# A change to a kernel

A Trainium2 kernel in raw Bass. Each change is traced through the code before it is run; then its result is given, and at the end why.

## The inputs

From the reference program:

~~~python
D_MODEL = 1024
BATCH = 1
SEQ = 256
DEPTH = 1
D_MIX = D_MODEL
ATT_WIDTH = D_MIX // 2
POOL_WIDTH = D_MIX - ATT_WIDTH
HEAD_DIM = 64
N_HEADS = ATT_WIDTH // HEAD_DIM
IDX_HEADS = 4
IDX_DIM = 64
IDX_ROPE_DIM = 32
INDEX_TOPK = 256
POOL_WINDOWS = (2, 4, 8, 16)
N_POOL_GROUPS = len(POOL_WINDOWS)
POOL_CH = POOL_WIDTH // N_POOL_GROUPS
D_FF = 2816
ROPE_THETA = 10000.0
NORM_EPS = 1e-6
Q_BLOCK = 128
IN_SPLITS = (ATT_WIDTH, ATT_WIDTH, ATT_WIDTH, IDX_HEADS * IDX_DIM, IDX_DIM, IDX_HEADS, POOL_WIDTH)
IN_COLS = sum(IN_SPLITS)
CHUNK = 128
A_WIDTH = D_MODEL
A_HEADS = 8
A_HEAD_DIM = A_WIDTH // A_HEADS
B_WIDTH = D_MODEL
B_GROUPS = 16
B_GROUP_DIM = B_WIDTH // B_GROUPS
CONV_WIDTH = 3
D_FF_2 = ((8 * D_MODEL // 3 + 127) // 128) * 128
N_IN = 2 * A_WIDTH + 3 * B_WIDTH + 2 * D_MODEL
EPS = 1e-6
_drawn_inputs = setup_inputs
def setup_inputs(seed=0):
    out = dict(first_inputs(seed))
    for name, value in second_inputs(seed + 1).items():
        if name != "x":
            out[name + "_2"] = value
    return out
def setup_inputs(seed=0):
    import zlib
    import numpy as np
    out = dict(_drawn_inputs(seed))
    spreads = {}
    factors = {'ffn1_norm': 2.995,
     'q_norm': 8.0,
     'k_norm': 8.0,
     'ffn2_norm': 6.077,
     'sgu_norm_2': 36.528,
     'sgu_b_2': 33.128,
     'ffn2_norm_2': 29.32,
     'pool_scale': 3.932,
     'ffn1_norm_2': 8.0,
     'mix_norm_2': 4.77}
    for name, (base, spread) in spreads.items():
        noise = np.random.default_rng([zlib.crc32(name.encode()), seed]).standard_normal(out[name].shape)
        drawn = base * np.exp(spread * noise) if base else spread * noise
        out[name] = __import__('jax').numpy.asarray(drawn.astype(out[name].dtype))
    for name, factor in factors.items():
        out[name] = (out[name] * factor).astype(out[name].dtype)
    return out
~~~

## The kernel

This version passes the check below. Parts that the changes do not touch are left out, as marked.

~~~python
from contextlib import ExitStack
import numpy as np
import concourse.bass as bass
from concourse import mybir
F32 = mybir.dt.float32
F32R = mybir.dt.float32r
BF16 = mybir.dt.bfloat16
ALU = mybir.AluOpType
ACT = mybir.ActivationFunctionType
AX = mybir.AxisListType
P = 128
D = 1024
S = 256
KC = D // P
TT = S // P
FF = 2816
FC = FF // P
HEADS, HD = 8, 64
ATT = HEADS * HD
PAIRS = ATT // P
IH, ID, IROT = 4, 64, 32
TOPK = 64
POOLS = (2, 4, 8, 16)
THETA = 10000.0
EPS = 1e-6
SGU_HEADS = 8
CONV = 3
BW = 1024
HALF = BW // 2
RING = 4
IDX_W = IH * ID + ID + IH
IDX_K = BW // IDX_W
IDX_B = -(-KC // IDX_K)
TOK_K = BW // 512
TOK_B = KC // TOK_K
FFN_B = 3 * FC
UP_B = 2 * FC
LEAD = 6
LOOPED = FC - LEAD
MIX1_B = 4 * TOK_B + IDX_B + KC
CONV_B, GATE_B = 3 * KC, 4 * KC
MIX2_B = 2 * TOK_B + CONV_B + KC + GATE_B + KC
START = np.cumsum([0, FFN_B, MIX1_B, FFN_B, FFN_B, MIX2_B, FFN_B]).tolist()
BLOCKS = START[-1]
X_NEW = np.cumsum([0, KC, 4, KC, KC, 4, KC]).tolist()
COLS = {"ffn1": 0, "mix": 8, "ffn2": 16, "ffn1_2": 24, "mix_2": 32, "ffn2_2": 40, "final": 48, "sgu": 56,
        "conv": 64, "pool": 88}
NCOLS = 92
PHASE_GAIN = ["ffn1", "mix", "ffn2", "ffn1_2", "mix_2", "ffn2_2", "final"]
C_COS, C_SIN, C_ICOS, C_ISIN, C_ID, C_BAND = 0, 128, 256, 288, 320, 448
NCONST = 448 + 2 * 4 * 256
UNSEL, NEG, MASKED = -3.0e38, -2.0e38, -1.0e30
def build(nc, stream, x_in, cols_in, rows_in, const_in, sgu_w_in, pool_w_in, out):
    ctx = ExitStack()
    with ctx:
        def sb(name, shape, dt=F32):
            return ctx.enter_context(nc.sbuf_tensor(name, shape, dt))
        def sem(name):
            return ctx.enter_context(nc.semaphore(name))
# ... lines 60 to 65 left out
        x_sq = sb("x_sq", [P, KC, S])
# ... lines 67 to 82 left out
        end_ms, end_root, end_nt, end_r = (end_tile[:, n, :] for n in range(4))
        tmp = sb("tmp", [P, 4, S])
        sum_s, gate_s, up_s, silu = tmp[:, 0:2, :], tmp[:, 0, :], tmp[:, 1, :], tmp[:, 2, :]
        low_s = sb("low_s", [P, 2, S])
        hid_b = sb("hid_b", [P, 2, S])
        y_b = sb("y_b", [P, 2, S])
        wide = sb("wide", [P, 3 * KC, 2, S], F32R)
        hid_hl, mix_hl, ya_hl, yb_hl = wide[:, 0:FC], wide[:, 0:KC], wide[:, KC:2 * KC], wide[:, 2 * KC:3 * KC]
        hid_hi, hid_lo = hid_hl[:, :, 0, :], hid_hl[:, :, 1, :]
# ... lines 92 to 94 left out
        q_tok = sb("q_tok", [P, 2 * TT, ATT])
        qk_a = sb("qk_a", [P, 2 * TT, ATT])
        qk_b = x_sq[:].rearrange("p (a b) s -> p a (b s)", b=2)
        v_tok = sb("v_tok", [P, TT, D])
        u_tok = v_tok[:, :, ATT:2 * ATT]
        qk_ss = sb("qk_ss", [P, 2 * TT * HEADS])
        qk_ms = sb("qk_ms", [P, 2 * TT * HEADS])
        qk_root = sb("qk_root", [P, 2 * TT * HEADS])
# ... lines 103 to 109 left out
            "p (a t h d) -> p a t h d", a=4, t=TT, h=IH + 2)
        qiT = sb("qiT", [P, 2, S])
        kiT = sb("kiT", [P, S])
        rel = x_sq[:].rearrange("p (t h) s -> p t h s", t=TT)
        score = sb("score", [P, TT, S])
        work = sb("work", [P, TT, S])
        top8 = sb("top8", [P, TT, 8])
        bias = sb("bias", [P, TT, S])
        qT = q_tok[:, 0:2, :].rearrange("p a (b s) -> p (a b) s", b=2)
# ... lines 119 to 133 left out
        pair = [ctx.enter_context(nc.psum_tensor(f"pair{i}", [P, 2, 512], F32)) for i in range(4)]
        bank = [pair[i // 2][:, i % 2, :] for i in range(8)]
        ident = const[:, C_ID:C_ID + P]
        def acc(m):
            return bank[m // 2][:, (m % 2) * S:(m % 2 + 1) * S]
# ... lines 139 to 176 left out
        q_copied = sem("q_copied")
        qk_sq = sem("qk_sq")
        qk_ms_done = sem("qk_ms_done")
        qk_root_done = sem("qk_root_done")
        qk_normed = sem("qk_normed")
        qk_cos = sem("qk_cos")
        qk_sin = sem("qk_sin")
# ... lines 184 to 189 left out
        u_copied = sem("u_copied")
        idx_dots = sem("idx_dots")
        rel_done = sem("rel_done")
        score_sum = sem("score_sum")
        score_done = sem("score_done")
        top_found = sem("top_found")
        top_taken = sem("top_taken")
        score_masked = sem("score_masked")
        sel_done = sem("sel_done")
        bias_done = sem("bias_done")
        pool_mean = sem("pool_mean")
# ... lines 201 to 243 left out
        def _(sp):
# ... lines 245 to 261 left out
            for c in range(4):
                sp.wait_ge(out_ready, c + 1)
                sp.dma_start(out[:, 2 * c:2 * c + 2, :], x_sq[:, 2 * c:2 * c + 2, :]).then_inc(stored, 16)
            sp.wait_ge(stored, 64)
        @block.gpsimd
        def _(pool):
            nc.gpsimd.memset(zeros[:], 0.0).then_inc(filled, 1)
            nc.gpsimd.memset(ones[:], 1.0).then_inc(filled, 1)
            nc.gpsimd.memset(conv_in[:], 0.0).then_inc(filled, 1)
            def add_squares(p):
                for k in range(1, KC):
                    pool.wait_ge(x_sq_done, KC * p + k + 1)
                    if k > 1:
                        pool.wait_ge(x_sq_added, (KC - 1) * p + k - 1)
                    nc.gpsimd.tensor_tensor(x_sq[:, 0, :], x_sq[:, 0, :], x_sq[:, k, :], ALU.add).then_inc(x_sq_added, 1)
            def hidden_lo(e):
                for f in range(FC):
                    pool.wait_ge(hid_hi_done, FC * e + f + 1)
                    nc.gpsimd.tensor_tensor(hid_lo[:, f, :], hid_b[:, f % 2, :], hid_hi[:, f, :].bitcast(F32),
                                            ALU.subtract).then_inc(hid_split, 1)
            add_squares(0)
            pool.dma_start(const[:], const_in).then_inc(const_loaded, 16)
            pool.dma_start(rows[:], rows_in).then_inc(rows_loaded, 16)
            pool.dma_start(pool_w[:], pool_w_in).then_inc(pool_loaded, 16)
            pool.dma_start(sgu_w[:], sgu_w_in).then_inc(sgu_loaded, 16)
            pool.wait_ge(const_loaded, 16)
            pool.wait_ge(rows_loaded, 16)
            cos = const[:, C_COS:C_COS + P].rearrange("p (t d) -> p t d", t=TT)
            sin = const[:, C_SIN:C_SIN + P].rearrange("p (t d) -> p t d", t=TT)
# ... lines 291 to 295 left out
                    nc.gpsimd.tensor_tensor(rope_s[:, a, t, 0:h], gain[:, h:HD], sin[:, t, 0:h], ALU.mult)
                    last = nc.gpsimd.tensor_tensor(rope_s[:, a, t, h:HD], gain[:, 0:h], sin[:, t, h:HD], ALU.mult)
                    last.then_inc(tables_made, 1)
            hidden_lo(0)
            add_squares(1)
            pool.wait_ge(tables_made, 4)
            def heads_of(tile):
                return tile.rearrange("p (h d) -> p h d", d=HD)
            def cosine_terms(a):
                for t in range(TT):
                    nc.gpsimd.tensor_tensor(heads_of(qk_a[:, 2 * a + t, :]), heads_of(q_tok[:, 2 * a + t, :]),
                                            rope_c[:, a, t, :].unsqueeze(1).to_broadcast([P, HEADS, HD]),
                                            ALU.mult).then_inc(qk_cos, 1)
            def sine_terms(a):
                for t in range(TT):
                    src, dst = heads_of(q_tok[:, 2 * a + t, :]), heads_of(qk_b[:, 2 * a + t, :])
                    for lo, hi in ((0, h), (h, 0)):
                        nc.gpsimd.tensor_tensor(dst[:, :, lo:lo + h], src[:, :, hi:hi + h],
                                                rope_s[:, a, t, lo:lo + h].unsqueeze(1).to_broadcast([P, HEADS, h]),
                                                ALU.mult).then_inc(qk_sin, 1)
            def terms_together(a):
                pool.wait_ge(qk_sin, 4 * (a + 1))
                pool.wait_ge(qk_cos, 2 * (a + 1))
                for t in range(TT):
                    nc.gpsimd.tensor_tensor(qk_b[:, 2 * a + t, :], qk_b[:, 2 * a + t, :], qk_a[:, 2 * a + t, :],
                                            ALU.add).then_inc(qk_roped, 1)
            pool.wait_ge(qk_normed, 1)
            cosine_terms(0)
            for t in range(TT):
                n = (t + 1) * P
                pool.wait_ge(score_done, t + 1)
                nc.gpsimd.affine_select(out=work[:, t, 0:n], in_=score[:, t, 0:n], compare_op=ALU.is_ge, fill=NEG,
                                        base=t * P, pattern=[[-1, n]], channel_multiplier=1).then_inc(score_masked, 1)
            sine_terms(0)
            terms_together(0)
            pool.wait_ge(qk_normed, 2)
            cosine_terms(1)
            sine_terms(1)
            terms_together(1)
            for t in range(TT):
                n = (t + 1) * P
                pool.wait_ge(sel_done, t + 1)
                nc.gpsimd.affine_select(out=bias[:, t, 0:n], in_=score[:, t, 0:n], compare_op=ALU.is_ge, fill=MASKED,
                                        base=t * P, pattern=[[-1, n]], channel_multiplier=1).then_inc(bias_done, 1)
            add_squares(2)
            hidden_lo(1)
            add_squares(3)
            hidden_lo(2)
            add_squares(4)
            for m in range(KC):
                pool.wait_ge(u_gelu, m + 1)
                pool.wait_ge(sg_done, m + 1)
                nc.gpsimd.tensor_tensor(u_s[:, m, :], u_s[:, m, :], sg[:, m, :], ALU.mult).then_inc(ya_done, 1)
            add_squares(5)
            hidden_lo(3)
        @block.scalar
        def _(act):
            def split(n, i=0, per=0):
                if n >= BLOCKS:
                    return
                slot = n % RING
                act.wait_ge(arrived[slot], 16 * (n // RING + 1) + 16 * (per // RING) * i)
                if n >= RING:
                    act.wait_ge(w_used, n - RING + 1 + per * i)
                nc.scalar.activation(w_hi[:, slot, :], w_raw[:, slot, :], ACT.Copy).then_inc(w_hi_done, 1)
            def square(p, k):
                nc.scalar.activation(x_sq[:, k, :], x[:, k, :], ACT.Square).then_inc(x_sq_done, 1)
            def input_hi(p, k):
                g = COLS[PHASE_GAIN[p]] + k
                nc.scalar.activation(x_hi[:, k, :], x[:, k, :], ACT.Identity, scale=cols[:, g:g + 1]).then_inc(x_hi_done, 1)
            def gained(k):
                g = COLS["final"] + k
                nc.scalar.activation(x[:, k, :], x[:, k, :], ACT.Identity, scale=cols[:, g:g + 1]).then_inc(x_gained, 1)
# ... lines 369 to 383 left out
            def paired_input(p):
                for c in range(4):
                    act.wait_ge(x_new, X_NEW[p - 1] + c + 1)
                    input_hi(p, 2 * c)
                    input_hi(p, 2 * c + 1)
                    if 1 <= c < 3:
                        square(p, 2 * c - 2)
                        square(p, 2 * c - 1)
                split(START[p] + 2)
                for k in range(4, KC):
                    square(p, k)
            def rms_root(p):
                act.wait_ge(ms_done, p + 1)
                nc.scalar.activation(root[:], ms[:], ACT.Sqrt).then_inc(root_done, 1)
            def ffn(e, n0, p):
                for b in range(3, 8):
                    split(n0 + b)
                rms_root(p)
                def fetch(f, j, i=0):
                    act.wait_ge(w_used, n0 + 2 * f + 2 + 8 * i)
                    nc.scalar.activation(low_s[:], pair[j][:, :, S:2 * S], ACT.Copy).then_inc(low_copied, 1)
                def gate(f):
                    act.wait_ge(gate_scaled, FC * e + 1 + f)
                    nc.scalar.activation(silu, gate_s, ACT.Silu).then_inc(silu_done, 1)
                def hidden(f, i=0):
                    act.wait_ge(hid_done, FC * e + 1 + f + 4 * i)
                    nc.scalar.activation(hid_hi[:, bass.ds(4 * i + f, 1), :], hid_b[:, f % 2, :].unsqueeze(1),
                                         ACT.Copy).then_inc(hid_hi_done, 1)
                def step(f, i=0):
                    fetch(f - 2, f % 4, i)
                    hidden(f - 3, i)
                    split(n0 + 2 * f + 2, i, 8)
                    gate(4 * i + (f - 2))
                    split(n0 + 2 * f + 3, i, 8)
# ... lines 418 to 438 left out
                def output(m):
                    act.wait_ge(x_new, X_NEW[p] + m + 1)
                    if p < 5:
                        input_hi(p + 1, m)
                    square(p + 1, m)
                    if p == 5:
                        act.wait_ge(x_sq_done, KC * 6 + m + 1)
                        gained(m)
                if p == 5:
                    act.wait_ge(spare_set, 1)
                    nc.scalar.activation(spare[:], zeros[:, 0:1], ACT.Sqrt).then_inc(spare_set, 1)
                for b in range(1, FC):
                    split(n0 + UP_B + b + 3)
# ... lines 452 to 455 left out
            def attention_mixer(n0, p):
# ... lines 457 to 461 left out
                act.wait_ge(r_col_done, 1)
                def tokens_out(dst, src, used, done):
                    act.wait_ge(w_used, n0 + used)
                    for t in range(TT):
                        nc.scalar.activation(dst[t], src[t], ACT.Identity, scale=r_col[:, t:t + 1]).then_inc(done, 1)
                tokens_out([q_tok[:, 0, :], q_tok[:, 1, :]], [bank[4][:, :], bank[5][:, :]], 4, q_copied)
                split(n0 + 10)
                split(n0 + 11)
                tokens_out([q_tok[:, 2, :], q_tok[:, 3, :]], [bank[6][:, :], bank[7][:, :]], 8, q_copied)
                split(n0 + 12)
                split(n0 + 13)
                split(n0 + 14)
                act.wait_ge(w_used, n0 + 11)
                q_w = IH * ID
# ... lines 476 to 478 left out
                    nc.scalar.activation(idx_tok[:, t, q_w + ID:q_w + 2 * ID], src[:, q_w:q_w + ID], ACT.Identity, scale=r)
                    nc.scalar.activation(idx_w[:, t, :], src[:, q_w + ID:IDX_W], ACT.Identity,
                                         scale=r_col16[:, t:t + 1]).then_inc(idx_copied, 1)
                for a in range(2):
                    act.wait_ge(q_copied, 2 * a + 2)
                    nc.scalar.activation(qk_a[:, 2 * a:2 * a + 2, :], q_tok[:, 2 * a:2 * a + 2, :],
                                         ACT.Square).then_inc(qk_sq, 1)
                split(n0 + 15)
                split(n0 + 16)
                act.wait_ge(idx_T, 1)
                nc.scalar.activation(qiT[:].rearrange("p c s -> p (c s)"), bank[6][:, :], ACT.Copy).then_inc(idx_T_copied, 1)
                nc.scalar.activation(kiT[:], bank[7][:, 0:S], ACT.Copy).then_inc(idx_T_copied, 1)
                split(n0 + 17)
                act.wait_ge(qk_ms_done, 1)
                nc.scalar.activation(qk_root[:], qk_ms[:], ACT.Sqrt).then_inc(qk_root_done, 1)
                split(n0 + 18)
                tokens_out([u_tok[:, 0, :], u_tok[:, 1, :]], [bank[2][:, :], bank[3][:, :]], 15, u_copied)
                act.wait_ge(idx_dots, 1)
                for t in range(TT):
                    n = (t + 1) * P
                    for odd in range(2):
                        nc.scalar.activation(rel[:, t, odd::2, 0:n],
                                             bank[6 * t + odd][:, 0:2 * n].rearrange("p (h s) -> p h s", h=2),
                                             ACT.Relu).then_inc(rel_done, 1)
                split(n0 + 19)
                for g in range(4):
                    act.wait_ge(pool_mean, g // 2 + 1)
                    nc.scalar.activation(pool_in[:, g, :], bank[2 + g // 2][:, (g % 2) * S:(g % 2 + 1) * S],
# ... lines 507 to 548 left out
            def gated_mixer(n0, p):
# ... lines 550 to 563 left out
                for t in range(TT):
                    nc.scalar.activation(qk_a[:, 2 * t:2 * t + 2, :].rearrange("p a c -> p (a c)"), v_tok[:, t, :],
                                         ACT.Square, accum_out=v_ss[:, 0, t:t + 1]).then_inc(v_sq, 1)
                with act.Fori(0, 2) as i:
                    for j in range(4):
# ... lines 569 to 580 left out
                def u_act(m):
                    act.wait_ge(u_scaled, m + 1)
                    nc.scalar.activation(u_s[:, m, :], u_s[:, m, :], ACT.Gelu_apprx_tanh).then_inc(u_gelu, 1)
                def ya_part(m):
                    act.wait_ge(ya_done, m + 1)
                    nc.scalar.activation(ya_hi[:, m, :], u_s[:, m, :], ACT.Copy).then_inc(ya_hi_done, 1)
# ... lines 587 to 639 left out
        def _(dve):
            steps = [0]
            def step(ins):
                steps[0] += 1
                ins.then_inc(dve_step, 1)
                dve.wait_ge(dve_step, steps[0])
            def split(n, i=0, per=0):
                if n >= BLOCKS:
                    return
                slot = n % RING
                dve.wait_ge(w_hi_done, n + 1 + per * i)
                nc.vector.tensor_tensor(w_lo[:, slot, :], w_raw[:, slot, :], w_hi[:, slot, :].bitcast(F32),
                                        ALU.subtract).then_inc(w_split, 1)
            def input_lo(p, k):
                g = COLS[PHASE_GAIN[p]]
                dve.wait_ge(x_hi_done, 8 * p + k + 1)
                nc.vector.scalar_tensor_tensor(x_lo[:, k, :], x[:, k, :], cols[:, g + k:g + k + 1],
                                               x_hi[:, k, :].bitcast(F32), ALU.mult, ALU.subtract).then_inc(x_split, 1)
# ... lines 658 to 671 left out
            def inv_root(ms_ap, root_ap, nt, r):
                step(nc.vector.reciprocal(r, root_ap))
                step(nc.vector.scalar_tensor_tensor(nt, ms_ap, -0.5, r, ALU.mult, ALU.mult))
                step(nc.vector.tensor_tensor(nt, nt, r, ALU.mult))
                return nc.vector.scalar_tensor_tensor(r, nt, 1.5, r, ALU.add, ALU.mult)
            def mean_square(p):
                dve.wait_ge(sumsq_done, p + 1)
                nc.vector.tensor_scalar(ms[:], bank[STAT[p]][:, 0:S], 1.0 / D, EPS, ALU.mult, ALU.add).then_inc(ms_done, 1)
            def inverse_root(p):
                dve.wait_ge(root_done, p + 1)
                inv_root(ms[:], root[:], newton[:], rstd[:]).then_inc(rstd_done, 1)
                dve.wait_ge(rstd_done, p + 1)
            def rms(p):
                mean_square(p)
                inverse_root(p)
            def token_scales(n):
                dve.wait_ge(rT_done, n)
                for t in range(TT):
                    last = nc.vector.tensor_copy(r_col[:, t:t + 1], bank[2][:, t * P:t * P + 1])
                    step(last)
                nc.vector.tensor_scalar(r_col16[:], r_col[:], IH ** -0.5 * ID ** -0.5, None,
                                        ALU.mult).then_inc(r_col_done, 1)
            def ffn(e, n0, p):
# ... lines 695 to 698 left out
                inverse_root(p)
                def add(f, j, reused=True):
                    if reused:
                        dve.wait_ge(hid_done, FC * e + f)
                    dve.wait_ge(low_copied, FC * e + 1 + f)
                    nc.vector.tensor_tensor(sum_s, pair[j][:, :, 0:S], low_s[:], ALU.add).then_inc(parts_added, 1)
                    dve.wait_ge(parts_added, FC * e + 1 + f)
                    nc.vector.tensor_tensor(gate_s, gate_s, rstd[:], ALU.mult).then_inc(gate_scaled, 1)
                def product(f, slot, reused=True):
                    dve.wait_ge(silu_done, FC * e + 1 + f)
                    if reused:
                        dve.wait_ge(hid_split, FC * e + f - 1)
                    nc.vector.tensor_tensor(hid_b[:, slot, :], silu, up_s, ALU.mult).then_inc(hid_done, 1)
                def step(f, i=0):
                    add(4 * i + (f - 2), f % 4)
                    split(n0 + 2 * f + 2, i, 8)
                    product(4 * i + (f - 2), f % 2)
                    split(n0 + 2 * f + 3, i, 8)
# ... lines 717 to 733 left out
                def output(m):
                    if DOWN_ENDS[m]:
                        dve.wait_ge(w_used, n0 + UP_B + DOWN_LAST[m] + 1)
                    else:
                        dve.wait_ge(down_done, (KC - 2) * e + m + 1 - sum(DOWN_ENDS[:m]))
                    y_s = y_b[:, m % 2, :]
                    nc.vector.tensor_reduce(y_s, bank[m % 4].rearrange("p (a s) -> p s a", a=2), AX.X,
                                            ALU.add).then_inc(down_read, 1)
                    dve.wait_ge(down_read, KC * e + m + 1)
                    nc.vector.scalar_tensor_tensor(y_s, y_s, 0.5, rstd[:], ALU.mult, ALU.mult).then_inc(y_scaled, 1)
                    dve.wait_ge(y_scaled, KC * e + m + 1)
                    nc.vector.tensor_tensor(x[:, m, :], x[:, m, :], y_s, ALU.add).then_inc(x_new, 1)
                for b in range(1, FC):
                    split(n0 + UP_B + b + 3)
# ... lines 748 to 755 left out
            def attention_mixer(n0, p):
# ... lines 757 to 759 left out
                for b in range(6, 10):
                    split(n0 + b)
                token_scales(1)
                for b in range(10, 15):
                    split(n0 + b)
                dve.wait_ge(idx_copied, 2)
                heads = idx_tok[:].rearrange("p t (h d) -> p t h d", d=ID)
                h = IROT // 2
# ... lines 768 to 775 left out
                step(nc.vector.tensor_tensor(t4, x1, sin, ALU.mult))
                nc.vector.tensor_tensor(x1, t1, t2, ALU.subtract).then_inc(idx_roped, 1)
                nc.vector.tensor_tensor(x2, t3, t4, ALU.add).then_inc(idx_roped, 1)
                split(n0 + 15)
                split(n0 + 16)
                for a in range(2):
                    dve.wait_ge(qk_sq, a + 1)
                    step(nc.vector.tensor_reduce(qk_ss[:, 16 * a:16 * a + 16],
                                                 qk_a[:, 2 * a:2 * a + 2, :].rearrange("p t (h d) -> p (t h) d", d=HD),
                                                 AX.X, ALU.add))
                nc.vector.tensor_scalar(qk_ms[:], qk_ss[:], 1.0 / HD, EPS, ALU.mult, ALU.add).then_inc(qk_ms_done, 1)
                split(n0 + 17)
                dve.wait_ge(qk_root_done, 1)
                step(inv_root(qk_ms[:], qk_root[:], qk_nt[:], qk_r[:]))
                for a in range(2):
                    heads = q_tok[:, 2 * a:2 * a + 2, :].rearrange("p t (h d) -> p (t h) d", d=HD)
                    nc.vector.tensor_tensor(heads, heads, qk_r[:, 16 * a:16 * a + 16].unsqueeze(2).to_broadcast([P, 16, HD]),
                                            ALU.mult).then_inc(qk_normed, 1)
                for hd in range(IH):
                    for t in range(TT):
                        n = (t + 1) * P
                        dst, w = score[:, t, 0:n], idx_w[:, t, hd:hd + 1]
                        if hd == 0:
                            dve.wait_ge(rel_done, 2 * t + 2)
                            last = nc.vector.tensor_scalar(dst, rel[:, t, hd, 0:n], w, None, ALU.mult)
                        else:
                            dve.wait_ge(score_sum, TT * hd + t - 1)
                            last = nc.vector.scalar_tensor_tensor(dst, rel[:, t, hd, 0:n], w, dst, ALU.mult, ALU.add)
                        last.then_inc(score_done if hd == IH - 1 else score_sum, 1)
                split(n0 + 18)
                def top_round(r):
                    for t in range(TT):
                        if r:
                            dve.wait_ge(top_taken, TT * (r - 1) + t + 1)
                        else:
                            dve.wait_ge(score_masked, t + 1)
                        nc.vector.max(top8[:, t, :], work[:, t, 0:(t + 1) * P]).then_inc(top_found, 1)
                    for t in range(TT):
                        dve.wait_ge(top_found, TT * r + t + 1)
                        nc.vector.match_replace(work[:, t, 0:(t + 1) * P], top8[:, t, :], work[:, t, 0:(t + 1) * P],
                                                UNSEL).then_inc(top_taken, 1)
                for r in range(4):
                    top_round(r)
                split(n0 + 19)
                for g in range(4):
                    dve.wait_ge(mix_hi_done, 2 * (g // 2) + 2)
# ... lines 822 to 824 left out
                                                   mix_hi[:, PAIRS + g, :].bitcast(F32), ALU.mult,
                                                   ALU.subtract).then_inc(mix_split, 1)
                top_round(4)
                split(n0 + 20)
                top_round(5)
                top_round(6)
                split(n0 + 21)
                top_round(7)
                for t in range(TT):
                    dve.wait_ge(top_taken, TOPK // 8 * TT - 1 + t)
                    nc.vector.tensor_scalar(score[:, t, 0:(t + 1) * P], work[:, t, 0:(t + 1) * P], UNSEL, MASKED,
                                            ALU.not_equal, ALU.mult).then_inc(sel_done, 1)
                for b in range(22, 24):
                    split(n0 + b)
                dve.wait_ge(bias_done, 2)
                for s in range(1, HEADS + 4):
                    if s <= HEADS:
# ... lines 842 to 855 left out
                    if 2 <= s <= HEADS + 1:
# ... lines 857 to 859 left out
                        for t in range(TT):
                            n = (t + 1) * P
                            nc.vector.tensor_scalar(prob[:, hd % 2, t, 0:n], prob[:, hd % 2, t, 0:n],
                                                    rsum[:, hd, t:t + 1], None, ALU.mult).then_inc(prob_done, 1)
                    if s - 1 in MIX1_SPLITS:
                        split(n0 + 24 + MIX1_SPLITS.index(s - 1))
                residual(p)
            def gated_mixer(n0, p):
# ... lines 868 to 877 left out
                with dve.Fori(0, 2) as i:
                    for j in range(4):
# ... lines 880 to 889 left out
                        def tap(k):
                            return cols[:, bass.ds(m + (COLS["conv"] + k * KC), 1)]
                        dve.wait_ge(conv_read, m + 1)
                        nc.vector.tensor_scalar(conv_a, conv_in[:, 0:S], tap(0), None, ALU.mult).then_inc(conv_mid, 1)
                        for k in (1, 2):
                            dve.wait_ge(conv_mid, 3 * m + k)
                            nc.vector.scalar_tensor_tensor(conv_a, conv_in[:, k:S + k], tap(k), conv_a, ALU.mult,
                                                           ALU.add).then_inc(conv_mid, 1)
                        dve.wait_ge(conv_mid, 3 * m + 3)
                        nc.vector.tensor_tensor(conv_y, conv_a, gb_s, ALU.mult).then_inc(conv_done, 1)
# ... lines 900 to 904 left out
                dve.wait_ge(v_sq, 2)
                nc.vector.tensor_scalar(v_ss[:, 1, :], v_ss[:, 0, :], 1.0 / D, EPS, ALU.mult, ALU.add).then_inc(v_ms_done, 1)
                dve.wait_ge(v_root_done, 1)
                step(inv_root(v_ss[:, 1, :], v_ss[:, 2, :], v_ss[:, 3, :], v_ss[:, 4, :]))
# ... lines 909 to 913 left out
                def u_scale(m):
                    dve.wait_ge(w_used, n0 + 32 + m + 1)
                    nc.vector.tensor_tensor(u_s[:, m, :], bank[4 + m % 4][:, 0:S], rstd[:], ALU.mult).then_inc(u_scaled, 1)
                def ya_part(m):
                    dve.wait_ge(ya_hi_done, m + 1)
                    nc.vector.tensor_tensor(ya_lo[:, m, :], u_s[:, m, :], ya_hi[:, m, :].bitcast(F32),
                                            ALU.subtract).then_inc(ya_split, 1)
# ... lines 921 to 1002 left out
        def _(pe):
            def three(dst, a_hi, a_lo, b_hi, b_lo, first, last):
                nc.tensor.matmul(dst, a_hi, b_hi, start=first, stop=False, skip_group_check=True)
                nc.tensor.matmul(dst, a_hi, b_lo, start=False, stop=False, skip_group_check=True)
                return nc.tensor.matmul(dst, a_lo, b_hi, start=False, stop=last, skip_group_check=True)
            def both(dst, a_hi, a_lo, b_hl, first, last):
                nc.tensor.matmul(dst, a_hi, b_hl.rearrange("p a s -> p (a s)"), start=first, stop=False, skip_group_check=True)
                return nc.tensor.matmul(dst[:, 0:S], a_lo, b_hl[:, 0, :], start=False, stop=last, skip_group_check=True)
            def wide_block(n, dst, b_hl, i=0, per=0):
                slot = n % RING
                pe.wait_ge(w_split, n + 1 + per * i)
                for k in range(KC):
                    w = slice(k * P, (k + 1) * P)
                    last = both(dst[:], w_hi[:, slot, w], w_lo[:, slot, w], b_hl[:, k, :, :], k == 0, k == KC - 1)
                last.then_inc(w_used, 1)
            def feature_block(n, dst, b_hi, b_lo, i=0, per=0, p=None, ready=None):
                slot = n % RING
                pe.wait_ge(w_split, n + 1 + per * i)
                for k in range(KC):
                    if p is not None:
                        pe.wait_ge(x_split, 8 * p + k + 1)
                    if ready is not None:
                        pe.wait_ge(ready, k + 1)
                    w = slice(k * P, (k + 1) * P)
                    last = three(dst, w_hi[:, slot, w], w_lo[:, slot, w], b_hi[:, k, :], b_lo[:, k, :], k == 0, k == KC - 1)
                last.then_inc(w_used, 1)
            def token_block(n, b, per_block, width, dst, p=None):
                slot = n % RING
                pe.wait_ge(w_split, n + 1)
                for kk in range(min(per_block, KC - b * per_block)):
                    k = b * per_block + kk
                    if p is not None:
                        pe.wait_ge(x_split, 8 * p + k + 1)
                    for t in range(TT):
                        tok, w = slice(t * P, (t + 1) * P), slice(kk * width, (kk + 1) * width)
                        last = three(dst[t][:, 0:width], x_hi[:, k, tok], x_lo[:, k, tok], w_hi[:, slot, w],
                                     w_lo[:, slot, w], k == 0, k == KC - 1)
                last.then_inc(w_used, 1)
            def chunk_block(n, b_hi, b_lo, i=0, per=0, first=False, part=range(KC)):
                slot = n % RING
                pe.wait_ge(w_split, n + 1 + per * i)
                for m in part:
                    w = slice(m * P, (m + 1) * P)
                    last = three(acc(m), w_hi[:, slot, w], w_lo[:, slot, w], b_hi, b_lo, first and m % 2 == 0, False)
                    if m == KC - 1:
                        last.then_inc(w_used, 1)
            def last_chunk(n, b_hi, b_lo):
                slot = n % RING
                pe.wait_ge(w_split, n + 1)
                for m in range(KC):
                    w = slice(m * P, (m + 1) * P)
                    last = three(acc(m), w_hi[:, slot, w], w_lo[:, slot, w], b_hi, b_lo, False, True)
                    if m % 2 and m < KC - 1:
                        last.then_inc(acc_done, 1)
                last.then_inc(w_used, 1)
            def sum_squares(p):
                pe.wait_ge(x_sq_added, (KC - 1) * (p + 1))
                nc.tensor.matmul(bank[STAT[p]][:, 0:S], ones[:], x_sq[:, 0, :], start=True, stop=True,
                                 skip_group_check=True).then_inc(sumsq_done, 1)
            def token_scales(p):
                pe.wait_ge(rstd_done, p + 1)
                for t in range(TT):
                    last = nc.tensor.transpose(bank[2][:, t * P:(t + 1) * P], rstd[:, t * P:(t + 1) * P], ident)
                last.then_inc(rT_done, 1)
# ... lines 1067 to 1082 left out
                def chunk(f, j, i=0):
                    wide_block(n0 + 2 * f, bank[2 * j], x_hl, i, 8)
                    wide_block(n0 + 2 * f + 1, bank[2 * j + 1], x_hl, i, 8)
# ... lines 1086 to 1115 left out
            def attention_mixer(n0, p):
# ... lines 1117 to 1128 left out
                pe.wait_ge(idx_roped, 2)
                pe.wait_ge(q_copied, 4)
                for c in range(3):
                    for t in range(TT):
                        dst = bank[6 + c // 2][:, (c % 2) * S + t * P:(c % 2) * S + (t + 1) * P]
                        last = nc.tensor.transpose(dst, idx_tok[:, t, c * P:(c + 1) * P], ident)
                last.then_inc(idx_T, 1)
                for b in range(2, 4):
                    token_block(n0 + 11 + b, b, TOK_K, 512, (bank[2], bank[3]))
                pe.wait_ge(idx_T_copied, 2)
                for t in range(TT):
                    for hd in range(IH):
# ... lines 1141 to 1143 left out
                        last = nc.tensor.matmul(dst, qiT[rows_, hd // 2, t * P:(t + 1) * P], kiT[rows_, 0:n], start=True,
                                                stop=True, skip_group_check=True)
                last.then_inc(idx_dots, 1)
                token_block(n0 + 15, 0, TOK_K, 512, (bank[4], bank[5]))
                band = const[:, C_BAND:].rearrange("p (t g s) -> p t g s", t=TT, g=4)
                pe.wait_ge(u_copied, 2)
                for g in range(4):
                    for t in range(TT):
# ... lines 1152 to 1168 left out
                def pooled(g, part=range(KC)):
                    chunk_block(n0 + 19 + g, mix_hi[:, PAIRS + g, :], mix_lo[:, PAIRS + g, :], first=(g == 0), part=part)
# ... lines 1171 to 1299 left out
DOWN_LAST = [((m + 1) * FC - 1) // KC for m in range(KC)]
DOWN_ENDS = [((m + 1) * FC) % KC == 0 for m in range(KC)]
STAT = [3, 3, 3, 3, 3, 3, 4]
WARM = 16
def _cols(a):
    return np.asarray(a, np.float32).reshape(-1, P).T
def _features(w):
    return w.reshape(KC, P, -1, P).transpose(2, 1, 0, 3).reshape(-1, P, BW)
def _tokens(w, per_block):
    width = w.shape[1]
    n = -(-KC // per_block)
    out = np.zeros((n, P, BW), np.float32)
    for k in range(KC):
        b, j = divmod(k, per_block)
        out[b, :, j * width:(j + 1) * width] = w[k * P:(k + 1) * P]
    return out
def _chunks(w):
    return w.reshape(-1, P, BW)
def _ffn(gate, up, down):
    g, u = _features(gate), _features(up)
    d = down.reshape(FC, P, KC, P).transpose(2, 0, 1, 3).reshape(FC, KC, P, P).transpose(0, 2, 1, 3).reshape(FC, P, BW)
    return np.concatenate([np.stack([w[f] for f in range(FC) for w in (g, u)]), d])
# ... lines 1322 to 1324 left out
    def tables(half):
        inv = np.float32(THETA) ** (-np.arange(half, dtype=np.float32) / np.float32(half))
        ang = pos[:, None] * inv[None, :]
        return np.cos(ang), np.sin(ang)
# ... lines 1329 to 1343 left out
def kernel(**inputs):
# ... lines 1345 to 1381 left out
    args = [nc.dram_tensor(k, v.shape, F32, kind="ExternalInput").ap() for k, v in arrays.items()]
    args.append(nc.dram_tensor("out", (P, KC, S), F32, kind="ExternalOutput").ap())
# ... lines 1384 to 1388 left out
~~~

## The check

Each version is built for the chip and then run in the instruction-level simulator with its race detector on. The run must end, and the outputs must be finite and agree with the reference within bounds. A version can fail by a data race, a semaphore race, a deadlock, NaN or inf, wrong values, a read of memory that it has not written, or a refusal by the build. The simulator fills memory that was never written with NaN and refuses most reads of bytes that still belong to an earlier tile.

## Change 1, to the kernel above

~~~diff
--- before.py
+++ after.py
@@ -83,9 +83,8 @@
         end_ms, end_root, end_nt, end_r = (end_tile[:, n, :] for n in range(4))
         tmp = sb("tmp", [P, 4, S])
         sum_s, gate_s, up_s, silu = tmp[:, 0:2, :], tmp[:, 0, :], tmp[:, 1, :], tmp[:, 2, :]
-        low_s = sb("low_s", [P, 2, S])
-        hid_b = sb("hid_b", [P, 2, S])
-        y_b = sb("y_b", [P, 2, S])
+        side = sb("side", [P, 6, S])
+        low_s, hid_b, y_b = side[:, 0:2, :], side[:, 2:4, :], side[:, 4:6, :]
         wide = sb("wide", [P, 3 * KC, 2, S], F32R)
         hid_hl, mix_hl, ya_hl, yb_hl = wide[:, 0:FC], wide[:, 0:KC], wide[:, KC:2 * KC], wide[:, 2 * KC:3 * KC]
         hid_hi, hid_lo = hid_hl[:, :, 0, :], hid_hl[:, :, 1, :]
@@ -110,9 +109,9 @@
             "p (a t h d) -> p a t h d", a=4, t=TT, h=IH + 2)
         qiT = sb("qiT", [P, 2, S])
         kiT = sb("kiT", [P, S])
-        rel = x_sq[:].rearrange("p (t h) s -> p t h s", t=TT)
+        rel = (side[:, 4:6, :].rearrange("p a (b s) -> p (a b) s", b=2), side[:, 0:4, :])
         score = sb("score", [P, TT, S])
-        work = sb("work", [P, TT, S])
+        causal = sb("causal", [P, TT, S])
         top8 = sb("top8", [P, TT, 8])
         bias = sb("bias", [P, TT, S])
         qT = q_tok[:, 0:2, :].rearrange("p a (b s) -> p (a b) s", b=2)
@@ -194,7 +193,7 @@
         score_done = sem("score_done")
         top_found = sem("top_found")
         top_taken = sem("top_taken")
-        score_masked = sem("score_masked")
+        causal_made = sem("causal_made")
         sel_done = sem("sel_done")
         bias_done = sem("bias_done")
         pool_mean = sem("pool_mean")
@@ -296,6 +295,10 @@
                     nc.gpsimd.tensor_tensor(rope_s[:, a, t, 0:h], gain[:, h:HD], sin[:, t, 0:h], ALU.mult)
                     last = nc.gpsimd.tensor_tensor(rope_s[:, a, t, h:HD], gain[:, 0:h], sin[:, t, h:HD], ALU.mult)
                     last.then_inc(tables_made, 1)
+            nc.gpsimd.memset(score[:], 0.0).then_inc(causal_made, 1)
+            pool.wait_ge(causal_made, 1)
+            nc.gpsimd.affine_select(out=causal[:], in_=score[:], compare_op=ALU.is_ge, fill=NEG, base=0,
+                                    pattern=[[P, TT], [-1, S]], channel_multiplier=1).then_inc(causal_made, 1)
             hidden_lo(0)
             add_squares(1)
             pool.wait_ge(tables_made, 4)
@@ -321,22 +324,12 @@
                                             ALU.add).then_inc(qk_roped, 1)
             pool.wait_ge(qk_normed, 1)
             cosine_terms(0)
-            for t in range(TT):
-                n = (t + 1) * P
-                pool.wait_ge(score_done, t + 1)
-                nc.gpsimd.affine_select(out=work[:, t, 0:n], in_=score[:, t, 0:n], compare_op=ALU.is_ge, fill=NEG,
-                                        base=t * P, pattern=[[-1, n]], channel_multiplier=1).then_inc(score_masked, 1)
             sine_terms(0)
             terms_together(0)
             pool.wait_ge(qk_normed, 2)
             cosine_terms(1)
             sine_terms(1)
             terms_together(1)
-            for t in range(TT):
-                n = (t + 1) * P
-                pool.wait_ge(sel_done, t + 1)
-                nc.gpsimd.affine_select(out=bias[:, t, 0:n], in_=score[:, t, 0:n], compare_op=ALU.is_ge, fill=MASKED,
-                                        base=t * P, pattern=[[-1, n]], channel_multiplier=1).then_inc(bias_done, 1)
             add_squares(2)
             hidden_lo(1)
             add_squares(3)
@@ -464,11 +457,17 @@
                     act.wait_ge(w_used, n0 + used)
                     for t in range(TT):
                         nc.scalar.activation(dst[t], src[t], ACT.Identity, scale=r_col[:, t:t + 1]).then_inc(done, 1)
+                def token_squares(a):
+                    act.wait_ge(q_copied, 2 * a + 2)
+                    nc.scalar.activation(qk_a[:, 2 * a:2 * a + 2, :], q_tok[:, 2 * a:2 * a + 2, :],
+                                         ACT.Square).then_inc(qk_sq, 1)
                 tokens_out([q_tok[:, 0, :], q_tok[:, 1, :]], [bank[4][:, :], bank[5][:, :]], 4, q_copied)
                 split(n0 + 10)
+                token_squares(0)
                 split(n0 + 11)
                 tokens_out([q_tok[:, 2, :], q_tok[:, 3, :]], [bank[6][:, :], bank[7][:, :]], 8, q_copied)
                 split(n0 + 12)
+                token_squares(1)
                 split(n0 + 13)
                 split(n0 + 14)
                 act.wait_ge(w_used, n0 + 11)
@@ -479,27 +478,23 @@
                     nc.scalar.activation(idx_tok[:, t, q_w + ID:q_w + 2 * ID], src[:, q_w:q_w + ID], ACT.Identity, scale=r)
                     nc.scalar.activation(idx_w[:, t, :], src[:, q_w + ID:IDX_W], ACT.Identity,
                                          scale=r_col16[:, t:t + 1]).then_inc(idx_copied, 1)
-                for a in range(2):
-                    act.wait_ge(q_copied, 2 * a + 2)
-                    nc.scalar.activation(qk_a[:, 2 * a:2 * a + 2, :], q_tok[:, 2 * a:2 * a + 2, :],
-                                         ACT.Square).then_inc(qk_sq, 1)
+                act.wait_ge(qk_ms_done, 1)
+                nc.scalar.activation(qk_root[:], qk_ms[:], ACT.Sqrt).then_inc(qk_root_done, 1)
                 split(n0 + 15)
-                split(n0 + 16)
                 act.wait_ge(idx_T, 1)
                 nc.scalar.activation(qiT[:].rearrange("p c s -> p (c s)"), bank[6][:, :], ACT.Copy).then_inc(idx_T_copied, 1)
                 nc.scalar.activation(kiT[:], bank[7][:, 0:S], ACT.Copy).then_inc(idx_T_copied, 1)
+                split(n0 + 16)
                 split(n0 + 17)
-                act.wait_ge(qk_ms_done, 1)
-                nc.scalar.activation(qk_root[:], qk_ms[:], ACT.Sqrt).then_inc(qk_root_done, 1)
-                split(n0 + 18)
-                tokens_out([u_tok[:, 0, :], u_tok[:, 1, :]], [bank[2][:, :], bank[3][:, :]], 15, u_copied)
                 act.wait_ge(idx_dots, 1)
                 for t in range(TT):
                     n = (t + 1) * P
                     for odd in range(2):
-                        nc.scalar.activation(rel[:, t, odd::2, 0:n],
+                        nc.scalar.activation(rel[t][:, odd::2, :],
                                              bank[6 * t + odd][:, 0:2 * n].rearrange("p (h s) -> p h s", h=2),
                                              ACT.Relu).then_inc(rel_done, 1)
+                tokens_out([u_tok[:, 0, :], u_tok[:, 1, :]], [bank[2][:, :], bank[3][:, :]], 15, u_copied)
+                split(n0 + 18)
                 split(n0 + 19)
                 for g in range(4):
                     act.wait_ge(pool_mean, g // 2 + 1)
@@ -760,8 +755,19 @@
                 for b in range(6, 10):
                     split(n0 + b)
                 token_scales(1)
-                for b in range(10, 15):
-                    split(n0 + b)
+                def token_square_sums(a):
+                    dve.wait_ge(qk_sq, a + 1)
+                    step(nc.vector.tensor_reduce(qk_ss[:, 16 * a:16 * a + 16],
+                                                 qk_a[:, 2 * a:2 * a + 2, :].rearrange("p t (h d) -> p (t h) d", d=HD),
+                                                 AX.X, ALU.add))
+                split(n0 + 10)
+                token_square_sums(0)
+                split(n0 + 11)
+                split(n0 + 12)
+                token_square_sums(1)
+                nc.vector.tensor_scalar(qk_ms[:], qk_ss[:], 1.0 / HD, EPS, ALU.mult, ALU.add).then_inc(qk_ms_done, 1)
+                split(n0 + 13)
+                split(n0 + 14)
                 dve.wait_ge(idx_copied, 2)
                 heads = idx_tok[:].rearrange("p t (h d) -> p t h d", d=ID)
                 h = IROT // 2
@@ -776,46 +782,43 @@
                 step(nc.vector.tensor_tensor(t4, x1, sin, ALU.mult))
                 nc.vector.tensor_tensor(x1, t1, t2, ALU.subtract).then_inc(idx_roped, 1)
                 nc.vector.tensor_tensor(x2, t3, t4, ALU.add).then_inc(idx_roped, 1)
-                split(n0 + 15)
-                split(n0 + 16)
-                for a in range(2):
-                    dve.wait_ge(qk_sq, a + 1)
-                    step(nc.vector.tensor_reduce(qk_ss[:, 16 * a:16 * a + 16],
-                                                 qk_a[:, 2 * a:2 * a + 2, :].rearrange("p t (h d) -> p (t h) d", d=HD),
-                                                 AX.X, ALU.add))
-                nc.vector.tensor_scalar(qk_ms[:], qk_ss[:], 1.0 / HD, EPS, ALU.mult, ALU.add).then_inc(qk_ms_done, 1)
-                split(n0 + 17)
                 dve.wait_ge(qk_root_done, 1)
                 step(inv_root(qk_ms[:], qk_root[:], qk_nt[:], qk_r[:]))
                 for a in range(2):
                     heads = q_tok[:, 2 * a:2 * a + 2, :].rearrange("p t (h d) -> p (t h) d", d=HD)
                     nc.vector.tensor_tensor(heads, heads, qk_r[:, 16 * a:16 * a + 16].unsqueeze(2).to_broadcast([P, 16, HD]),
                                             ALU.mult).then_inc(qk_normed, 1)
+                split(n0 + 15)
+                split(n0 + 16)
+                dve.wait_ge(causal_made, 2)
                 for hd in range(IH):
                     for t in range(TT):
                         n = (t + 1) * P
                         dst, w = score[:, t, 0:n], idx_w[:, t, hd:hd + 1]
                         if hd == 0:
                             dve.wait_ge(rel_done, 2 * t + 2)
-                            last = nc.vector.tensor_scalar(dst, rel[:, t, hd, 0:n], w, None, ALU.mult)
+                            last = nc.vector.scalar_tensor_tensor(dst, rel[t][:, hd, :], w, causal[:, t, 0:n], ALU.mult, ALU.add)
                         else:
                             dve.wait_ge(score_sum, TT * hd + t - 1)
-                            last = nc.vector.scalar_tensor_tensor(dst, rel[:, t, hd, 0:n], w, dst, ALU.mult, ALU.add)
+                            last = nc.vector.scalar_tensor_tensor(dst, rel[t][:, hd, :], w, dst, ALU.mult, ALU.add)
                         last.then_inc(score_done if hd == IH - 1 else score_sum, 1)
-                split(n0 + 18)
+                split(n0 + 17)
                 def top_round(r):
                     for t in range(TT):
                         if r:
                             dve.wait_ge(top_taken, TT * (r - 1) + t + 1)
                         else:
-                            dve.wait_ge(score_masked, t + 1)
-                        nc.vector.max(top8[:, t, :], work[:, t, 0:(t + 1) * P]).then_inc(top_found, 1)
+                            dve.wait_ge(score_done, t + 1)
+                        nc.vector.max(top8[:, t, :], score[:, t, 0:(t + 1) * P]).then_inc(top_found, 1)
                     for t in range(TT):
                         dve.wait_ge(top_found, TT * r + t + 1)
-                        nc.vector.match_replace(work[:, t, 0:(t + 1) * P], top8[:, t, :], work[:, t, 0:(t + 1) * P],
+                        nc.vector.match_replace(score[:, t, 0:(t + 1) * P], top8[:, t, :], score[:, t, 0:(t + 1) * P],
                                                 UNSEL).then_inc(top_taken, 1)
-                for r in range(4):
-                    top_round(r)
+                top_round(0)
+                top_round(1)
+                split(n0 + 18)
+                top_round(2)
+                top_round(3)
                 split(n0 + 19)
                 for g in range(4):
                     dve.wait_ge(mix_hi_done, 2 * (g // 2) + 2)
@@ -825,16 +828,20 @@
                                                    mix_hi[:, PAIRS + g, :].bitcast(F32), ALU.mult,
                                                    ALU.subtract).then_inc(mix_split, 1)
                 top_round(4)
+                top_round(5)
                 split(n0 + 20)
-                top_round(5)
                 top_round(6)
-                split(n0 + 21)
                 top_round(7)
                 for t in range(TT):
                     dve.wait_ge(top_taken, TOPK // 8 * TT - 1 + t)
-                    nc.vector.tensor_scalar(score[:, t, 0:(t + 1) * P], work[:, t, 0:(t + 1) * P], UNSEL, MASKED,
+                    nc.vector.tensor_scalar(bias[:, t, 0:(t + 1) * P], score[:, t, 0:(t + 1) * P], UNSEL, MASKED,
                                             ALU.not_equal, ALU.mult).then_inc(sel_done, 1)
-                for b in range(22, 24):
+                for t in range(TT):
+                    dve.wait_ge(sel_done, t + 1)
+                    own = slice(t * P, (t + 1) * P)
+                    nc.vector.scalar_tensor_tensor(bias[:, t, own], causal[:, t, own], MASKED, bias[:, t, own], ALU.max,
+                                                   ALU.min).then_inc(bias_done, 1)
+                for b in range(21, 24):
                     split(n0 + b)
                 dve.wait_ge(bias_done, 2)
                 for s in range(1, HEADS + 4):
@@ -1133,8 +1140,7 @@
                         dst = bank[6 + c // 2][:, (c % 2) * S + t * P:(c % 2) * S + (t + 1) * P]
                         last = nc.tensor.transpose(dst, idx_tok[:, t, c * P:(c + 1) * P], ident)
                 last.then_inc(idx_T, 1)
-                for b in range(2, 4):
-                    token_block(n0 + 11 + b, b, TOK_K, 512, (bank[2], bank[3]))
+                token_block(n0 + 13, 2, TOK_K, 512, (bank[2], bank[3]))
                 pe.wait_ge(idx_T_copied, 2)
                 for t in range(TT):
                     for hd in range(IH):
@@ -1144,6 +1150,7 @@
                         last = nc.tensor.matmul(dst, qiT[rows_, hd // 2, t * P:(t + 1) * P], kiT[rows_, 0:n], start=True,
                                                 stop=True, skip_group_check=True)
                 last.then_inc(idx_dots, 1)
+                token_block(n0 + 14, 3, TOK_K, 512, (bank[2], bank[3]))
                 token_block(n0 + 15, 0, TOK_K, 512, (bank[4], bank[5]))
                 band = const[:, C_BAND:].rearrange("p (t g s) -> p t g s", t=TT, g=4)
                 pe.wait_ge(u_copied, 2)
~~~

### Trace

1. Hunks in order.
- Allocation: `low_s`, `hid_b`, `y_b` become slices of `side` [P,6,S]; `rel` leaves `x_sq` and becomes a pair of views of `side`; `work` becomes `causal`, same size.
- Semaphore `score_masked` becomes `causal_made`.
- Pool: builds `causal` from a zeroed `score`; loses its two `affine_select` loops and their waits on `score_done` and `sel_done`.
- ACT: squares of q and k move up; the root moves before `split(n0 + 15)`; `rel` is copied before u; splits 16 and 18 move.
- DVE: square sums move up; scores start from `causal`; top rounds run in place on `score`; the bias is finished on DVE; splits 15 to 21 move.
- PE: block 14 moves behind the index dots.

2. Space and shapes. `side` is 6·256·4 = 6144 bytes per partition, the same as the three tiles of 2048. `causal` equals `work`. `rel[0] = side[:, 4:6, :]` split with b=2 gives [P,4,128]; `rel[1] = side[:, 0:4, :]` gives [P,4,256]. For t=0, n=128 and for t=1, n=256, so `rel[t][:, odd::2, :]` is [P,2,n] and matches the bank view `0:2 * n` with h=2. `rel[t][:, hd, :]` is [P,n], matching `dst`. `low_s[:]` and `hid_b[:, f % 2, :]` still index correctly. Shapes agree.

3. Can ACT's `rel` write meet live FFN data in `side`? ACT waits `idx_dots`, which PE increments after `pe.wait_ge(idx_roped, 2)`. DVE reaches that after the first FFN's `low_s` and `y_b` reads. Pool's `hid_b` reads increment `hid_split`, which gates the hidden lows that the down projection needs; the projection feeds `x_new` and hence the mixer. Afterwards DVE reads every `rel` slice with an increment of `score_sum` or `score_done`, and waits on them: hd=1 waits 1 and 2, hd=3 waits 5 and 6, the first top round waits `score_done` 1 and 2. The next FFN's writes come behind DVE's `residual`. No overlap on the printed lines. If the hidden index rope temporaries lie in `side`, `idx_roped` also puts them before `rel`.

4. Causal mask. Pool: memset `score`, `causal_made` = 1, wait 1, select, `causal_made` = 2. The GPSIMD page of the Trainium skill says consecutive Pool instructions are no barrier between cores; here there is a wait besides. The predicate is p + 128·t − s ≥ 0: t=0, p=0 keeps s=0; t=1, p=0 keeps s ≤ 128. All 2·256 elements are written. DVE waits `causal_made` 2 before its first write to `score`, so Pool's read of `score` is over as well. One engine supplies the increments.

5. Values. Allowed entries start as rel·w + 0. Masked ones start at −2e38 and later finite terms vanish in rounding, so they stay NEG, as the removed select gave. Replacement uses −3e38, distinct from NEG. Row 0 has one allowed entry, so 63 NEG entries get selected too and receive bias 0. Does the new mask catch them? `max(causal, -1e30)` is −1e30 there and `min` with 0 gives −1e30; where causal is 0 the min keeps the bias of 0 or −1e30. For t=1 the columns 0 to 127 are allowed in every row, so treating only `own` = 128:256 suffices. For t=0, `own` is the whole range. MASKED is an immediate and both tensors are fp32 in SBUF from partition 0. The result is the old bias.

6. In-place order. `top_round(0)` waits `score_done`; later rounds wait 2(r−1)+t+1 on `top_taken`. Bias waits 15 and 16 of 16. The second bias write waits `sel_done` t+1, and the consumer waits `bias_done` 2. Each dependent pair on DVE has a semaphore, which matters since the Vector engine page says the DRAIN after every DVE op does not make a same-engine read-after-write safe.

7. Removed Pool waits. `sine_terms(0)` used to follow `score_done`, which protected `rel` in `x_sq` from `qk_b`. `rel` is no longer there. The other old data is the squares in `x_sq`, added up into `x_sq[:, 0, :]`, which is read by `sum_squares(1)`; `qk_normed` comes after `rstd`, `r_col` and `q_copied`, all downstream of that matmul. Safe. `cosine_terms` overwrites `qk_a` after `qk_normed`; both reduces went through `step` earlier.

8. Early squares. `token_squares(0)` waits `q_copied` 2, `(1)` waits 4, both already issued on ACT. DVE's sums wait `qk_sq` 1 and 2. If the hidden rope temporaries shared `qk_a`, the version before would already have put ACT's squares, ungated by rope, beside DVE's rope; the printed order now finishes squares and sums before rope.

9. Does PE now overwrite PSUM that ACT still reads as dots? Formerly `qk_roped` implied `score_done`, thus finished reads of banks 0, 1, 6, 7. Now it does not. PE, however, waits `u_copied` 2 right after block 15, and ACT issues the four `rel` reads before the u copies. ScalarE is strict FIFO by the PSUM page, so u's increments follow those reads. The hidden attention lines after the band come behind that wait. Blocks 14 and 15 write banks 2 to 5, apart from the dots; the group opened in banks 2 and 3 is not cleared by starts elsewhere.

10. Deadlock walk. ACT `split(n0 + 10)` needs `w_used` n0+7. Split 14 needs n0+11, the end of block 10, whose `w_split` n0+11 is DVE's split 10, issued before the first sum wait. `qk_ms_done` comes before DVE's `idx_copied` wait, so ACT's root wait, after `idx_copied`, is met; `qk_root_done` then meets DVE. ACT split 15 needs n0+12: block 11. `idx_T` needs rope, which does not wait on the root. PE block 13 needs DVE split 13, done. ACT split 17 needs n0+14, block 13, which PE runs before waiting `idx_T_copied` 2, already given. Dots follow; block 14 needs split 14, done. The u copy waits n0+15, block 14. Split 19 needs n0+16: block 15, DVE split 15, before the score wait. DVE splits 17 to 19 wait on ACT work that needs no scores. Top rounds wait on nobody else, so moving splits 20 and 21 only delays. Orders on both engines stay ascending, so counts keep their meaning.

11. Left out: PE after the band, `residual`, parts of the attention mixer and the rope temporary's tile; no verdict is drawn from them. The riskiest new access is PE's reuse of the dot banks without `score_done` behind `qk_roped`, closed by `pe.wait_ge(u_copied, 2)` with `rel` ahead of u on ACT. Next is `rel` in `side`, closed by `act.wait_ge(idx_dots, 1)`. The forecast is a pass.

Verdict before the run: it passes the check (chance of passing: 86 in 100).

### Result

The version passed the check. It also gave the right result on a Trainium2 chip.

## Why change 1 passed

A near version failed with a data race:

~~~text
RaceCondition: Single-core race (core 0)
WRITE(x_sq) without proper synchronization with prior op WRITE(x_sq) which is Pool instruction #65, but this WRITE is only synchronized with Pool instructions through #62.
Prior Instruction I-236 :  PL TensorTensor out=[dt.float32@x_sq_set:[[2048, 128], [64, 8], [1, 32]]] in=[dt.float32@q_tok_set+32:[[2048, 128], [64, 8], [1, 32]], dt.float32@rope_s_set:[[256, 128], [0, 8], [1, 32]]] op=AluOpType.mult  update:S[qk_sin]++1
[cut]
~~~

From that version to this one:

~~~diff
--- before.py
+++ after.py
@@ -84,7 +84,6 @@
         tmp = sb("tmp", [P, 4, S])
         sum_s, gate_s, up_s, silu = tmp[:, 0:2, :], tmp[:, 0, :], tmp[:, 1, :], tmp[:, 2, :]
-        low_s = sb("low_s", [P, 2, S])
-        hid_b = sb("hid_b", [P, 2, S])
-        y_b = sb("y_b", [P, 2, S])
+        side = sb("side", [P, 6, S])
+        low_s, hid_b, y_b = side[:, 0:2, :], side[:, 2:4, :], side[:, 4:6, :]
         wide = sb("wide", [P, 3 * KC, 2, S], F32R)
         hid_hl, mix_hl, ya_hl, yb_hl = wide[:, 0:FC], wide[:, 0:KC], wide[:, KC:2 * KC], wide[:, 2 * KC:3 * KC]
@@ -111,5 +110,5 @@
         qiT = sb("qiT", [P, 2, S])
         kiT = sb("kiT", [P, S])
-        rel = x_sq[:].rearrange("p (t h) s -> p t h s", t=TT)
+        rel = (side[:, 4:6, :].rearrange("p a (b s) -> p (a b) s", b=2), side[:, 0:4, :])
         score = sb("score", [P, TT, S])
         causal = sb("causal", [P, TT, S])
@@ -492,5 +491,5 @@
                     n = (t + 1) * P
                     for odd in range(2):
-                        nc.scalar.activation(rel[:, t, odd::2, 0:n],
+                        nc.scalar.activation(rel[t][:, odd::2, :],
                                              bank[6 * t + odd][:, 0:2 * n].rearrange("p (h s) -> p h s", h=2),
                                              ACT.Relu).then_inc(rel_done, 1)
@@ -799,8 +798,8 @@
                         if hd == 0:
                             dve.wait_ge(rel_done, 2 * t + 2)
-                            last = nc.vector.scalar_tensor_tensor(dst, rel[:, t, hd, 0:n], w, causal[:, t, 0:n], ALU.mult, ALU.add)
+                            last = nc.vector.scalar_tensor_tensor(dst, rel[t][:, hd, :], w, causal[:, t, 0:n], ALU.mult, ALU.add)
                         else:
                             dve.wait_ge(score_sum, TT * hd + t - 1)
-                            last = nc.vector.scalar_tensor_tensor(dst, rel[:, t, hd, 0:n], w, dst, ALU.mult, ALU.add)
+                            last = nc.vector.scalar_tensor_tensor(dst, rel[t][:, hd, :], w, dst, ALU.mult, ALU.add)
                         last.then_inc(score_done if hd == IH - 1 else score_sum, 1)
                 split(n0 + 17)
~~~

The weakest place is the removed Pool wait `pool.wait_ge(score_done, t + 1)`. In the passing kernel it stood before `sine_terms(0)`, while `rel` and `qk_b` both lay in `x_sq`. It kept the sine writes behind DVE's last reads of `rel`, and so behind ACT's `Relu` writes. After the change Pool starts the sine terms once `qk_normed` is 1, and nothing orders them against the index dots.

The line that keeps this right is the new `rel = (side[:, 4:6, :]..., side[:, 0:4, :])`. `rel` and the sine terms no longer share bytes.

The near version keeps `rel = x_sq[:].rearrange(...)`. Its message names the earlier write: a Pool multiply into `x_sq` from `q_tok` and `rope_s`, updating `qk_sin`. With input offset 32 and output offset 0 it is the first half of the first sine term. The later write is not printed; the repair takes only `rel` out of `x_sq`, so it is a write to `rel`, and the only printed one is ACT's `Relu`, which waits for `idx_dots` and, on the printed lines, for no `qk_sin` count.

In `side`, the old FFN data is dead before `act.wait_ge(idx_dots, 1)` passes, because PE makes the dots only after DVE's `idx_roped`. The deciding rule comes from the message: two writes to the same bytes need an order.

The trace in hindsight. Step 7 decided it: it tied the removed `score_done` wait to `rel` in `x_sq` and closed it with the move. Step 3 closed the new home in `side`. Step 1 is false in "splits 15 to 21 move": DVE's `split(n0 + 19)` keeps its place behind `top_round(3)`, so six splits move (15 to 18, 20 and 21; the line of 20 is unchanged, but `top_round(5)` now stands before it). Steps 3 and 8 each carry an "if" about the rope temporaries, whose tile is left out. Step 9 mentions attention lines after the band that are not printed. Step 11 ranked the dot banks first, though the near run failed on `x_sq`. The pass settles, for the simulator's check, the doubts about bank reuse, the mask and the moved waits.

To carry over. When a change removes a cross-engine wait, list every pair of views over one SBUF tile that the wait kept apart, as with `rel` and `qk_b` in `x_sq`, and find for each pair either a remaining wait or separate bytes.
